# A change to a kernel

A Trainium2 kernel in raw Bass. Each change is traced through the code before it is run; then its result is given, and at the end why.

## The inputs

From the reference program:

~~~python
D_MODEL = 1024
BATCH = 1
SEQ = 256
DEPTH = 2
DEC_BATCH = 8
DEC_SEQ = 1
PAST_LEN = 2048
PAGE_SIZE = 128
POOL_WIDTH = D_MODEL // 2
POOL_WINDOWS = (2, 4, 8, 16)
POOL_GROUPS = len(POOL_WINDOWS)
POOL_GROUP_DIM = POOL_WIDTH // POOL_GROUPS
POOL_BUF = max(POOL_WINDOWS) - 1
RET_HEADS = 8
RET_HEAD_DIM = 64
RET_WIDTH = RET_HEADS * RET_HEAD_DIM
RET_CHUNK = 128
ROPE_THETA = 10000.0
MIX_WIDTH = POOL_WIDTH + RET_WIDTH
IN_WIDTH = POOL_WIDTH + 4 * RET_WIDTH
D_FF = 2816
N_EXPERTS = 8
TOP_K = 2
D_FF_EXPERT = 1408
N_DENSE = (DEPTH + 1) // 2
N_MOE = DEPTH // 2
PLE_DIM = 256
NORM_EPS = 1e-6
kernel_name = "hymba_pool_retention_moe_step"
_drawn_inputs = setup_inputs
def setup_inputs(seed: int = 0) -> dict:
    key = jax.random.key(seed)
    ks = jax.random.split(key, 24)
    f32 = jnp.float32
    nrm = lambda k, s, sc: jax.random.normal(k, s, f32) * sc
    return {
        "x_prompt": nrm(ks[0], (BATCH, SEQ, D_MODEL), 1.0),
        "x_sample": nrm(ks[1], (DEC_BATCH, DEC_SEQ, D_MODEL), 1.0),
        "state_pool": nrm(ks[2], (DEPTH, DEC_BATCH, POOL_BUF, POOL_WIDTH), 1.0),
        "state_ret": nrm(ks[3], (DEPTH, DEC_BATCH, RET_HEADS, RET_HEAD_DIM, RET_HEAD_DIM), 0.5),
        "p_prompt": nrm(ks[4], (DEPTH, BATCH, SEQ, PLE_DIM), 1.0),
        "p_sample": nrm(ks[5], (DEPTH, DEC_BATCH, DEC_SEQ, PLE_DIM), 1.0),
        "norm1": 1.0 + nrm(ks[6], (DEPTH, D_MODEL), 0.05),
        "w_in": nrm(ks[7], (DEPTH, D_MODEL, IN_WIDTH), D_MODEL ** -0.5),
        "w_pool": nrm(ks[8], (DEPTH, POOL_GROUPS, POOL_GROUP_DIM, POOL_GROUP_DIM), POOL_GROUP_DIM ** -0.5),
        "pool_scale": 1.0 + nrm(ks[9], (DEPTH, POOL_WIDTH), 0.1),
        "w_o": nrm(ks[10], (DEPTH, MIX_WIDTH, D_MODEL), MIX_WIDTH ** -0.5),
        "norm2": 1.0 + nrm(ks[11], (DEPTH, D_MODEL), 0.05),
        "ffn_w_gate": nrm(ks[12], (N_DENSE, D_MODEL, D_FF), D_MODEL ** -0.5),
        "ffn_w_up": nrm(ks[13], (N_DENSE, D_MODEL, D_FF), D_MODEL ** -0.5),
        "ffn_w_down": nrm(ks[14], (N_DENSE, D_FF, D_MODEL), D_FF ** -0.5),
        "moe_router": nrm(ks[15], (N_MOE, D_MODEL, N_EXPERTS), D_MODEL ** -0.5),
        "moe_w_gate": nrm(ks[16], (N_MOE, N_EXPERTS, D_MODEL, D_FF_EXPERT), D_MODEL ** -0.5),
        "moe_w_up": nrm(ks[17], (N_MOE, N_EXPERTS, D_MODEL, D_FF_EXPERT), D_MODEL ** -0.5),
        "moe_w_down": nrm(ks[18], (N_MOE, N_EXPERTS, D_FF_EXPERT, D_MODEL), D_FF_EXPERT ** -0.5),
        "w_ple": nrm(ks[19], (DEPTH, PLE_DIM, D_MODEL), PLE_DIM ** -0.5),
        "w_ple_gate": nrm(ks[20], (DEPTH, D_MODEL, D_MODEL), D_MODEL ** -0.5),
        "final_norm": 1.0 + nrm(ks[21], (D_MODEL,), 0.05),
    }
def setup_inputs(seed=0):
    import zlib
    import numpy as np
    out = dict(_drawn_inputs(seed))
    spreads = {}
    factors = {}
    for name, (base, spread) in spreads.items():
        noise = np.random.default_rng([zlib.crc32(name.encode()), seed]).standard_normal(out[name].shape)
        drawn = base * np.exp(spread * noise) if base else spread * noise
        out[name] = __import__('jax').numpy.asarray(drawn.astype(out[name].dtype))
    for name, factor in factors.items():
        out[name] = (out[name] * factor).astype(out[name].dtype)
    return out
~~~

## The kernel

This version passes the check below. Parts that the changes do not touch are left out, as marked.

~~~python
from contextlib import ExitStack
import numpy as np
import concourse.bass as bass
from concourse import mybir
F32 = mybir.dt.float32
F32R = mybir.dt.float32r
I32 = mybir.dt.int32
ALU = mybir.AluOpType
ACT = mybir.ActivationFunctionType
AX_X = mybir.AxisListType.X
P = 128
D = 1024
DC = D // P
NP = 256
NS = 8
T = NP + NS
DEPTH = 2
POOL_W = 512
PC = POOL_W // P
WINDOWS = (2, 4, 8, 16)
BUF = 15
HEADS, HD = 8, 64
RC = 512 // P
FF = 2816
NE = 8
# ... lines 26 to 29 left out
CAP = 96
CH = 128
STEPS = ((0, 512), (512, 512), (1024, 384))
PAD = 16
# ... lines 34 to 49 left out
def constants():
# ... lines 51 to 61 left out
    half = HD // 2
# ... lines 63 to 74 left out
    own = 2 * np.arange(RC)[None, :] + (p[:, None] // HD)
# ... lines 76 to 136 left out
U_MIX, A_MIX, F_MIX = [0], [0], [0]
# ... lines 138 to 173 left out
def ring(sizes, room, fresh=-1):
    at, taken, out = 0, [], []
    for k, n in enumerate(sizes):
        if at + n > room or k == fresh:
            at = 0
        last = max((i for i, (a, b) in enumerate(taken) if a < at + n and at < b), default=-1)
# ... lines 180 to 203 left out
def chunk_table():
# ... lines 205 to 211 left out
    for l in range(DEPTH):
        for j in range(len(W_IN)):
            unit(U_MIX[l] + j, [A_MIX[l] + 2 * j, A_MIX[l] + 2 * j + 1])
# ... lines 215 to 223 left out
PARTS_AT = {0: 0, 1: 8, 2: 16, 3: 24, 5: 32}
SQUARES_AT = {1: 0, 3: 8, 4: 16, 6: 24}
GAIN = {0: 0, 1: 2, 3: 1}
NORM_STAGE = {(0, "norm2"): 1, (1, "norm1"): 3, (2, "norm1"): 6}
NORM_ORDER = {(0, "norm1"): 0} | {k: i + 1 for i, k in enumerate(NORM_STAGE)}
# ... lines 229 to 237 stand in the diff
LANES = {"o0": 2, "o1": 2, "S": 2, "va": RC}
SIDE, FULL = {}, {}
_at = _full = 0
for _l in range(DEPTH):
    for _group in AFTER + [LAST[_l]]:
        for _s in _group:
            SIDE[_l, _s] = _at
            _at += 1
            _full += LANES.get(_s, 1)
            FULL[_l, _s] = _full
    for _s, _last in [("sc00", "sc01"), ("sc10", "sc11")] + [(f"rb{_c}", f"rb{RC - 1}") for _c in range(RC)]:
        FULL[_l, _s] = FULL[_l, _last]
SIDE[DEPTH, "norm1"] = _at
FULL[DEPTH, "norm1"] = _full + 1
# ... lines 252 to 270 left out
def program(nc, t):
    with ExitStack() as ctx:
        at = [16512]
# ... lines 274 to 288 left out
        xh = place("xh", [P, DC, T], F32R)
        xl = place("xl", [P, DC, T], F32R)
# ... lines 291 to 300 left out
        qk = place("qk", [P, 2, RC, T])
# ... lines 302 to 309 left out
        S = place("S", [P, NS, RC, HD])
        kv_at = at[0]
        vb = [place("vb0", [P, NS // 2, RC, HD], F32, ple_at), place("vb1", [P, NS // 2, RC, HD])]
# ... lines 313 to 387 left out
        bank = [ctx.enter_context(nc.psum_tensor(f"bank{i}", [P, 512], F32)) for i in range(8)]
# ... lines 389 to 396 left out
        side_full, side_free = sem("side_full"), sem("side_free")
        part_hi, part_lo, sq_ready, ss_added = sem("part_hi"), sem("part_lo"), sem("sq_ready"), sem("ss_added")
        std_ready = sem("std_ready")
        zeroed, cosed, roped, silu_g = sem("zeroed"), sem("cosed"), sem("roped"), sem("silu_g")
# ... lines 401 to 409 left out
        xt_hi, y_ready, trow_in = sem("xt_hi"), sem("y_ready"), sem("trow_in")
        pick_ready, rgv_ready, rg_full, rg_ready = sem("pick_ready"), sem("rgv_ready"), sem("rg_full"), sem("rg_ready")
# ... lines 412 to 422 left out
        swapped, v_out, vb_in = [sem("swapped0"), sem("swapped1")], sem("v_out"), [sem("vb_in0"), sem("vb_in1")]
        kv_ready, sbd_ready = sem("kv_ready"), sem("sbd_ready")
# ... lines 425 to 428 left out
            return const[0:rows, a:a + n]
        ident, mean = C("ident"), C("mean")
        decay = C("decay").rearrange("p (a c n) -> p a c n", a=2, c=RC)
        xi = C("xi").rearrange("p (c n) -> p c n", c=RC)
        wsel = C("wsel", NS * BUF).rearrange("p (g b) -> p g b", g=PC)
# ... lines 434 to 440 stand in the diff
        def h_final(eng, stage, m):
            if stage == 0:
                eng.wait_ge(gains_in, 16)
                eng.wait_ge(x_in[m // 2], 16)
            else:
# ... lines 446 to 457 left out
        def unit_half(x, u, half, at=LOW_AT):
            n = COLS[u] // 2
            return x[:, at[u] + half * n:at[u] + (half + 1) * n]
# ... lines 461 to 464 left out
        v_rows = nc.dram_tensor("v_rows", [2, NS, RC * HD], F32, kind="Internal").ap()
# ... lines 466 to 477 left out
        def _(sp):
            def load(u, src, n):
# ... lines 480 to 483 left out
                sp.dma_start(raw[:, LOW_AT[u]:LOW_AT[u] + n], src).then_inc(raw_landed[i % LANDINGS], 16)
            def load_rows(u, src):
# ... lines 486 to 491 left out
                sp.dma_start(dst, src.rearrange("(k p) w -> p k w", p=P)).then_inc(raw_landed[i % LANDINGS], 16)
# ... lines 493 to 495 left out
            def first_rows(half, landed):
# ... lines 497 to 499 left out
                src = t["w_in_rows"][half * n * P:(half + 1) * n * P, 0:w]
                sp.dma_start(dst, src.rearrange("(k p) w -> p k w", p=P)).then_inc(landed, 16)
# ... lines 502 to 537 left out
            sp.wait_ge(side_free, SIDE_MOE)
            with sp.If(sp.value_load(flag[0:1, 0:1], min_val=0, max_val=2 * T) > 0):
                with sp.Fori(0, NE) as e:
                    gate, up, down = (t[name][0][bass.ds(e, 1)].rearrange("a k w -> (a k) w")
                                      for name in ("moe_w_gate", "moe_w_up", "moe_w_down"))
                    for i in range(EC + DC):
                        for a, src in enumerate((gate, up) if i < EC else (down,)):
# ... lines 545 to 548 left out
                            sp.dma_start(dst, src[:, c * P:(c + 1) * P].rearrange("(k p) w -> p k w", p=P)).then_inc(o_landed[a], 16)
# ... lines 550 to 555 left out
        def _(pe):
# ... lines 557 to 563 left out
            def chunk(at, n, u, k, w, m, xhi, xlo, row_ready=None):
                if at >= 4:
                    pe.wait_ge(acc_free, n - 3)
                out = bank[at % 4][:, 0:T]
# ... lines 568 to 572 left out
                        pe.wait_ge(ready, before + (kc + 1))
                    mm = weights_first(out, H[:, kc, m * P:(m + 1) * P], L[:, kc, m * P:(m + 1) * P],
                                       xhi[:, kc, :], xlo[:, kc, :], kc == 0, kc == k - 1)
                return mm
            def unit_pair(u, n, xhi, xlo, row_ready=None, between=None):
# ... lines 578 to 585 stand in the diff
                L = unit_lo(u).rearrange("p (k w) -> p k w", k=DC)
                for half in range(2):
                    pe.wait_ge(lo_ready if half else first_lo, u + 1)
                    for k in range(4 * half, 4 * half + 4):
                        if u == 0:
                            pe.wait_ge(part_lo, k + 1)
                        for m in range(2):
                            own = slice(m * P, (m + 1) * P)
                            mm = weights_first(bank[2 * u + m][:, 0:T], H[:, k, own], L[:, k, own], xh[:, k, :], xl[:, k, :],
# ... lines 595 to 597 left out
                    if u and half == 0:
                        side_step(0, "norm1")
            def two_chunks(u, n, xhi, xlo, before):
# ... lines 601 to 603 left out
                for k in range(DC):
                    pe.wait_ge(part_lo, before + k + 1)
                    for c in range(2):
                        own = slice(c * P, (c + 1) * P)
                        mm = weights_first(bank[(n + c) % 4][:, 0:T], H[:, k, own], L[:, k, own], xhi[:, k, :], xlo[:, k, :],
# ... lines 609 to 611 left out
            def four_chunks(u, n, before, norm, norm_after):
                for first_row, rows in ((0, 6), (6, 2)):
                    for c in range(4):
# ... lines 615 to 619 left out
                        own = slice(c % 2 * P, (c % 2 + 1) * P)
# ... lines 621 to 627 left out
                        elif c == norm_after:
                            side_step(*norm)
            def feed_forward():
                four_chunks(U_FF[0], A_FF[0], PARTS_AT[1], (0, "norm2"), 1)
                for half in range(2):
                    n = Count(half)
                    for i, (kind, _, w, a, _) in enumerate(PART):
# ... lines 635 to 638 left out
                        for m in range(w):
                            down = kind == "down"
                            mm = chunk(n.chunk + a + m, n.chunk + (a + m), n.unit + i, EC if down else DC, w * P, m,
                                       fh if down else xh, fl if down else xl,
# ... lines 643 to 649 left out
                    chunk(A_PLE[l] + m, A_PLE[l] + m, u, 2, D, m, ph, pl).then_inc(acc_full if m < DC - 1 else unit_used, 1)
            def logits(chunks):
                i = SIDE[1, "lg"]
                pe.wait_ge(side_free, i - 3)
                for c in chunks:
# ... lines 655 to 666 stand in the diff
                i = SIDE[l, name]
                if i >= 4:
                    pe.wait_ge(side_free, i - 3)
                b = bank[side_bank(l, name)]
                if name in ("norm1", "norm2"):
# ... lines 672 to 685 left out
                elif name[:2] in ("kt", "vt"):
                    blk = int(name[2])
                    if name[0] == "k":
                        pe.wait_ge(roped, 2 * (l + 1))
                    else:
                        pe.wait_ge(acc_free, A_MIX[l] + 12)
                    for c in range(RC):
                        src = qk[:, 1, c, :] if name[0] == "k" else v[:, c, :]
                        mm = pe.transpose(b[:, c * P:(c + 1) * P], src[:, blk * CH:(blk + 1) * CH], ident)
                elif name == "vs":
                    pe.wait_ge(const_in, 64)
                    pe.wait_ge(acc_free, A_MIX[l] + 12)
                    for c in range(RC):
                        mm = pe.transpose(b[0:NS, c * P:(c + 1) * P], v[:, c, NP:T], ident)
                elif name[:2] == "sc":
                    pe.wait_ge(side_free, i + 1 - 3)
                    blk = int(name[2]) * CH
                    pe.wait_ge(roped, 2 * (l + 1))
                    for c in range(RC):
                        for hp in range(2):
# ... lines 706 to 708 left out
                            if c == RC - 1 and hp == 0:
                                mm.then_inc(side_full, 1)
                elif name == "win":
                    pe.wait_ge(layer_in, 64 * (l + 1))
                    for g in range(PC):
                        mm = pe.matmul(b[:, g * NS:(g + 1) * NS], buf[:, g * P:(g + 1) * P], wsel[:, g, :],
                                       start=True, stop=True)
                elif name == "S":
                    pe.wait_ge(side_free, SIDE[l, "kt1"] + 1)
                    for blk in range(2):
                        for c in range(RC):
                            for a in range(2):
                                at = (blk * RC + c) * HD
                                d = c * P + a * HD
                                mm = pe.matmul(b[a * HD:(a + 1) * HD, at:at + HD], kz[:, blk, d:d + HD], vrow[:, blk, c, a, :],
                                               start=True, stop=True)
                                if blk and c == RC - 1 and a == 0:
                                    mm.then_inc(side_full, 1)
                elif name in ("o0", "o1"):
                    blk = int(name[1])
                    pe.wait_ge(side_free, max(SIDE[l, f"sc{blk}1"], SIDE[l, f"vt{blk}"]) + 1)
# ... lines 730 to 732 left out
                    for c in range(RC):
                        for a in range(2):
                            mm = pe.matmul(b[a * HD:(a + 1) * HD, c * CH:(c + 1) * CH], vrow[:, blk, c, a, :], sc[:, a, c, :],
                                           start=True, stop=not blk)
                            if not blk and c == RC - 1 and a == 0:
                                mm.then_inc(side_full, 1)
                        if blk:
                            for a in range(2):
                                own = slice(a * HD, (a + 1) * HD)
# ... lines 742 to 749 stand in the diff
                elif name == "tail":
                    pe.wait_ge(acc_free, A_MIX[l] + 16)
                    for g in range(PC):
                        mm = pe.transpose(b[0:BUF + NS, g * P:(g + 1) * P], upad[:, g, PAD + NP - BUF:PAD + T], ident)
# ... lines 754 to 757 left out
                elif name[:2] == "mu":
                    pe.wait_ge(side_free, SIDE[l, "o1"] + 1)
                    mm = pe.matmul(b[:, 0:T], C("hmean"), o[:, int(name[2]), :], start=True, stop=True)
                elif name == "va":
                    pe.wait_ge(osq_ready, RC * (l + 1))
                    for c in range(RC):
                        mm = pe.matmul(b[c * LANE:(c + 1) * LANE, 0:T], C("hvar"), osq[:, c, :], start=True, stop=True)
                        if c < RC - 1:
                            mm.then_inc(side_full, 1)
                elif name[:2] == "rb":
                    pe.wait_ge(side_free, SIDE[l, "va"] + 1)
                    lane = slice(int(name[2]) * LANE, int(name[2]) * LANE + 2)
# ... lines 770 to 772 left out
                elif name == "lt":
                    pe.wait_ge(side_free, SIDE[1, "lg"] + 1)
# ... lines 775 to 798 left out
                mm.then_inc(side_full, 1)
# ... lines 800 to 840 left out
            def scatter(e, m):
                b = bank[scatter_bank(e, m)]
                last = e == NE - 1
# ... lines 844 to 852 left out
                own = slice(m * P, (m + 1) * P)
# ... lines 854 to 880 left out
            def down(e, i):
# ... lines 882 to 896 left out
                for half in range(2):
                    b = bank[y_bank(e) + half][0:CAP, :]
                    own = slice(half * 512, (half + 1) * 512)
# ... lines 900 to 903 left out
            def experts():
# ... lines 905 to 909 left out
                for kind, e in PHASES:
                    for i in range(GU_UNITS if kind == "gu" else DOWN):
                        if kind == "gu":
                            gate_up(e, i)
                            if e == 0 and i in FIRST_GATHER_AFTER:
                                g = FIRST_GATHER_AFTER[i]
                                pe.wait_ge(xe_lo, g - 1)
                                pe.wait_ge(side_free, SIDE[1, "tr3"] + 1)
# ... lines 918 to 924 left out
                            if e == 1 and i in FIRST_HID_AFTER:
# ... lines 926 to 928 left out
                                elif s == 1:
                                    pe.wait_ge(side_free, SIDE_MOE)
# ... lines 931 to 981 left out
                        mm = pe.matmul(bank[0][:, 0:T], owt[:, 0, k * P:(k + 1) * P], ohid[:, k, :],
                                       start=(k == 0), stop=(k == EC - 1))
                    mm.then_inc(o_used, 1)
            for l in range(DEPTH):
                if l:
# ... lines 987 to 996 stand in the diff
                for first_row in (0, PC):
                    for m in range(4):
                        u, n = U_WO[l] + m // 2, A_WO[l] + m
                        H = unit_hi(u).rearrange("p (k w) -> p k w", k=DC)
                        L = unit_lo(u).rearrange("p (k w) -> p k w", k=DC)
                        own = slice(m % 2 * P, (m % 2 + 1) * P)
# ... lines 1003 to 1005 left out
                        for k in range(first_row, first_row + PC):
                            if k < PC and m == 0:
                                pe.wait_ge(side_free, SIDE[l, f"wp{k}"] + 1)
                            if k >= PC and m == 0:
                                pe.wait_ge(mix_lo, RC * l + k - PC + 1)
                            mm = weights_first(bank[n % 4][:, 0:T], H[:, k, own], L[:, k, own], mh[:, k, :], ml[:, k, :],
# ... lines 1012 to 1014 left out
                        elif m == 2:
                            for c in range(RC):
                                side_step(l, f"rb{c}")
                for j in range(2, 4):
                    unit_pair(U_WO[l] + j, A_WO[l] + 2 * j, mh, ml)
                    if l and j == 2:
                        logits(range(4))
                        for name in ("tr0", "tr2", "tr4"):
                            side_step(1, name)
                if l:
                    for name in LAST[1][3:-1]:
# ... lines 1026 to 1048 left out
        def _(act):
            def hi(u):
# ... lines 1051 to 1054 left out
                act.activation(unit_hi(u), unit_raw(u), ACT.Copy).then_inc(hi_ready, 1)
# ... lines 1056 to 1058 left out
            def part(stage, m):
                dst = xh if stage in GAIN else mh
                scale = gains[:, GAIN[stage], m:m + 1] if stage in GAIN else 1.0
                act.activation(dst[:, m, :], h[:, m, :], ACT.Copy, scale=scale).then_inc(part_hi, 1)
# ... lines 1063 to 1101 left out
            def silu_g_part(l, c):
                act.wait_ge(acc_free, A_MIX[l] + 16 + c + 1)
                act.activation(sg[:, c, :], sg[:, c, :], ACT.Silu).then_inc(silu_g, 1)
# ... lines 1105 to 1121 left out
            def gathered(p, i, b):
# ... lines 1123 to 1126 left out
                else:
                    act.activation(xeh[:, i % 2 * 4:i % 2 * 4 + 4, i // 2, :],
                                   b[:, 0:4 * CAP].rearrange("p (c s) -> p c s", c=4), ACT.Copy).then_inc(xe_hi, 1)
            def hid_hi(e, s, b):
                n = STEPS[s][1] // P
                at = hid_slot(e, 4 * s)
                act.wait_ge(tr_full, hid_turn(e, s) + 1)
                act.activation(hh[:, at:at + n, :].rearrange("p c s -> p (c s)"), b[:, 0:n * CAP],
                               ACT.Copy).then_inc(hh_ready, 1)
            def silu_gate(e):
                act.wait_ge(rg_ready, e // 2 + 1)
                act.wait_ge(unit_used, U_FF[1] + MOE_AT["gu", e] + GU_UNITS - 2)
                for s, (lo, n) in enumerate(STEPS):
                    act.activation(hid[0:CAP, lo:lo + n], bank[s][0:CAP, 0:n], ACT.Silu,
                                   scale=rgs[0:CAP, e // 2 % 2, e % 2, 0:1]).then_inc(sgate_ready, 1)
            def y_out_hi(e):
# ... lines 1143 to 1146 left out
                for half in range(2):
                    act.activation(dst[0:CAP, half * 512:(half + 1) * 512], bank[y_bank(e) + half][0:CAP, :], ACT.Copy,
                                   scale=rgs[0:CAP, e // 2 % 2, e % 2, 1 + e:2 + e]).then_inc(y_hi, 1)
            def experts():
                for i in range(2):
                    gathered(0, i, bank[6 + i])
                for kind, e in PHASES:
                    for i in range(GU_UNITS if kind == "gu" else DOWN):
                        split_next(U_FF[1] + MOE_AT[kind, e] + i)
                        if kind == "gu":
                            if e == 0 and i in FIRST_GATHER_AFTER:
                                g = FIRST_GATHER_AFTER[i]
                                gathered(0, g, bank[6 + g % 2])
                                if g == STEPS_IN - 1:
                                    act.wait_ge(dm_ready, 1)
                                    act.activation(w1[:, :], dm[:, :], ACT.Sigmoid)
                                    act.activation(w2[:, :], dm[:, :], ACT.Sigmoid, scale=-1.0).then_inc(sig_ready, 1)
# ... lines 1164 to 1180 left out
            def hi_half(u, half):
                act.wait_ge(raw_landed[LANDING[u]] if u or half else top_in, 16)
                act.activation(unit_half(whi, u, half, HIGH_AT), unit_half(raw, u, half),
                               ACT.Copy).then_inc(hi_ready if half else first_hi, 1)
# ... lines 1185 to 1199 left out
            for l in range(DEPTH):
                for j in range(10):
                    ahead(U_MIX[l] + j)
                    if j == 0:
                        norm(l, "norm1")
                    if j == 7:
                        act.wait_ge(layer_in, 64 * (l + 1))
# ... lines 1207 to 1224 stand in the diff
                for g in range(PC):
# ... lines 1226 to 1232 stand in the diff
                for c in range(RC):
                    act.wait_ge(side_free, SIDE[l, f"rb{c}"] + 1)
                    act.activation(mh[:, PC + c, :], og[:, c, :], ACT.Copy).then_inc(mix_hi, 1)
                act.wait_ge(s_ready, 2 * (l + 1))
                act.activation(ph[:, :, :].rearrange("p a n -> p (a n)"), pin[:, :, :].rearrange("p a n -> p (a n)"),
                               ACT.Copy).then_inc(ple_hi, 1)
                for j in range(4):
# ... lines 1240 to 1243 left out
                    if l and j == 2:
                        act.wait_ge(state_out, 128)
                        act.activation(upperr[:, :], C("upper"), ACT.Copy).then_inc(upper_ready, 1)
# ... lines 1247 to 1250 left out
                if l:
# ... lines 1252 to 1254 left out
                    act.wait_ge(side_full, FULL[1, "rt"])
# ... lines 1256 to 1258 left out
                    act.activation(rs[0:NS, 2:3], b[0:NS, 2:3], ACT.Sqrt, bias=C("eps", NS)).then_inc(rowstd, 1)
# ... lines 1260 to 1266 left out
                    act.wait_ge(side_free, SIDE_MOE)
                    with act.If(act.value_load(flag[0:1, 0:1], min_val=0, max_val=2 * T) > 0):
# ... lines 1269 to 1275 left out
                        for m in range(DC):
                            act.activation(mh[:, m, :], h[:, m, :], ACT.Copy).then_inc(o_mh, 1)
# ... lines 1278 to 1297 left out
        def _(dve):
            steps = 0
            def step(ins):
                nonlocal steps
                steps += 1
                ins.then_inc(dve_step, 1)
# ... lines 1304 to 1344 left out
            def side(l, name):
                dve.wait_ge(side_full, FULL[l, name])
                return bank[side_bank(l, name)]
            def side_step(l, name):
                if name in ("norm1", "norm2"):
                    dve.wait_ge(std_ready, NORM_ORDER[l, name] + 1)
                    dve.reciprocal(rstd[:, :], rstd[:, :]).then_inc(side_free, 1)
                    dve.wait_ge(side_free, SIDE[l, name] + 1)
                    return
                b = side(l, name)
                if name[:2] == "kt":
                    last = dve.tensor_tensor(kz[:, int(name[2]), :].rearrange("p (a d) -> p a d", a=HEADS),
                                             b[:, :].rearrange("p (a d) -> p a d", a=HEADS),
                                             C("zeta").unsqueeze(2).to_broadcast([P, HEADS, HD]), ALU.mult)
                elif name[:2] == "vt":
                    last = dve.tensor_copy(vrow[:, int(name[2]), :, :, :].rearrange("p c a e -> p (c a e)"), b[:, :])
                elif name == "vs":
                    dve.wait_ge(zeroed, 4 * (l + 1))
                    src = b[0:NS, :].rearrange("p (c a e) -> p c a e", c=RC, a=2)
                    dve.tensor_copy(vsm[:, :, :], v[:, :, NP:T]).then_inc(vsm_ready, 1)
                    dve.tensor_copy(vs2[0:NS, :, :], src[:, :, 0, :])
                    last = dve.tensor_copy(vs2[32:32 + NS, :, :], src[:, :, 1, :])
                elif name[:2] == "sc":
                    hp = int(name[3])
                    last = dve.tensor_tensor(sc[:, hp, :, :], b[:, :].rearrange("p (c n) -> p c n", c=RC),
                                             decay[:, hp, :, :], ALU.mult)
                elif name == "win":
                    dve.wait_ge(acc_free, A_MIX[l] + 16)
                    last = dve.tensor_tensor(wsum[:, :, PAD + NP:], b[:, 0:PC * NS].rearrange("p (g s) -> p g s", g=PC),
                                             upad[:, :, PAD + NP:], ALU.add)
                elif name == "S":
                    dve.wait_ge(zeroed, 4 * (l + 1))
                    half = RC * HD
                    first_half = b[:, 0:half].rearrange("p (c e) -> p c e", c=RC)
                    for hp in range(2):
                        rows = slice(hp * HD, (hp + 1) * HD)
                        last = dve.tensor_copy(sbd[rows, :, rows], first_half[rows, :, :])
                    last.then_inc(sbd_ready, 1)
                    step(dve.tensor_tensor(s2[:, :, :], first_half, C("gchunk").unsqueeze(2).to_broadcast([P, RC, HD]), ALU.mult))
                    last = dve.tensor_tensor(s2[:, :, :], s2[:, :, :], b[:, half:2 * half].rearrange("p (c e) -> p c e", c=RC),
                                             ALU.add)
# ... lines 1386 to 1400 stand in the diff
                elif name[:2] == "wp":
                    g = int(name[2])
                    dve.wait_ge(mix_hi, 8 * l + g + 1)
                    last = dve.scalar_tensor_tensor(out=ml[:, g, :], in0=b[:, 0:T], scalar=pscale[:, l, g:g + 1],
                                                    in1=mh[:, g, :].bitcast(F32), op0=ALU.mult, op1=ALU.subtract)
                elif name[:2] == "mu":
                    c = int(name[2])
                    if c == 0:
                        dve.wait_ge(side_free, SIDE[l, "o1"] + 1)
                    last = dve.tensor_tensor(oc[:, c, :], o[:, c, :], b[:, 0:T], ALU.subtract)
                elif name == "va":
                    dve.wait_ge(stdv_ready, l + 1)
                    last = dve.reciprocal(rvar[:, :], rvar[:, :])
                elif name[:2] == "rb":
                    c = int(name[2])
                    dve.wait_ge(og_ready, RC * l + c + 1)
                    dve.tensor_tensor(og[:, c, :], og[:, c, :], b[:, 0:T], ALU.mult).then_inc(side_free, 1)
# ... lines 1418 to 1420 left out
                last.then_inc(side_free, 1)
            def rope(l, a):
# ... lines 1423 to 1426 left out
                dve.tensor_tensor(qk[:, a, :, :], qk[:, a, :, :], qs[:, :, :], ALU.add).then_inc(roped, 1)
# ... lines 1428 to 1431 left out
            def z_chunk(l, c):
                n = A_MIX[l] + c
                chunk_full(dve, n)
                part, i = divmod(c, 4)
                dst = (qk[:, 0, i, :], qk[:, 1, i, :], v[:, i, :], upad[:, i, PAD:PAD + T], sg[:, i, :])[part]
                if part == 1:
                    dve.scalar_tensor_tensor(out=dst, in0=bank[n % 4][:, 0:T], scalar=float(HD) ** -0.5, in1=rstd[:, :],
                                             op0=ALU.mult, op1=ALU.mult).then_inc(acc_free, 1)
                else:
                    dve.tensor_tensor(dst, bank[n % 4][:, 0:T], rstd[:, :], ALU.mult).then_inc(acc_free, 1)
            def pool_diff(l, g):
                dve.wait_ge(wsummed, PC * l + g + 1)
                dve.wait_ge(side_free, SIDE[l, "win"] + 1)
# ... lines 1445 to 1460 left out
            def token_lo(i):
# ... lines 1462 to 1465 left out
                dve.tensor_tensor(xtl[0:w, j, half * 512:(half + 1) * 512], b[0:w, :],
                                  xth[0:w, j, half * 512:(half + 1) * 512].bitcast(F32), ALU.subtract).then_inc(side_free, 1)
# ... lines 1468 to 1476 left out
            def route():
                dve.tensor_copy(lgs[:, :], side(1, "lg")[0:NE, 0:T]).then_inc(side_free, 1)
                dve.wait_ge(moe_zeroed, 5)
                b = side(1, "lt")
                for j, w in BLK:
                    last = dve.tensor_copy(r["lg"][0:w, j, :], b[0:w, j * NE:(j + 1) * NE])
# ... lines 1483 to 1557 left out
            def hid_lo(e, s, b):
                n = STEPS[s][1] // P
                at = hid_slot(e, 4 * s)
# ... lines 1561 to 1572 left out
            def y_out_lo(e):
# ... lines 1574 to 1579 left out
                for half in range(2):
                    own = slice(half * 512, (half + 1) * 512)
# ... lines 1582 to 1589 left out
            def experts():
                for i in range(2):
                    gathered(0, i, bank[6 + i])
                for kind, e in PHASES:
                    for i in range(GU_UNITS if kind == "gu" else DOWN):
                        split_next(U_FF[1] + MOE_AT[kind, e] + i)
                        if kind == "gu":
# ... lines 1597 to 1601 left out
                            if e == 0 and i == FIRST_RG_AFTER:
                                slot_values(0, bank[6])
                                dve.tensor_copy(flag[:, :], side(1, "over")[0:1, 0:1]).then_inc(side_free, 1)
# ... lines 1605 to 1654 left out
            for half in range(2):
                lo_half(1, half)
            for l in range(DEPTH):
                for j in range(10):
                    ahead(U_MIX[l] + j)
# ... lines 1660 to 1676 stand in the diff
                    if j == 6:
                        dve.tensor_tensor(qxi[:, :, :], qk[:, 0, :, CH:2 * CH], xi, ALU.mult).then_inc(qxi_ready, 1)
                for name in AFTER[10]:
                    side_step(l, name)
                mix_part(l, RC - 1)
# ... lines 1682 to 1740 left out
        def _(pool):
            steps = 0
            def step(ins):
                nonlocal steps
                steps += 1
                ins.then_inc(pool_step, 1)
# ... lines 1747 to 1804 left out
            for l in range(DEPTH):
# ... lines 1806 to 1813 left out
                for a in range(2):
                    pool.wait_ge(acc_free, A_MIX[l] + 4 * a + 4)
                    qs = (sg, o)[a]
                    for row in range(0, P, 32):
                        other = row + 32 if row % HD == 0 else row - 32
                        pool.dma_start(qs[row:row + 32, :, :].rearrange("p c n -> p (c n)"),
                                       qk[other:other + 32, a, :, :].rearrange("p c n -> p (c n)")).then_inc(swapped[a], 16)
                    if a == 1:
                        pool.dma_start(S[:, :, :, :], t["state_ret"][l]).then_inc(layer_in, 16)
# ... lines 1823 to 1830 left out
                pool.wait_ge(roped, 2 * l + 1)
                pool.wait_ge(zeroed, 4 * (l + 1))
                pool.wait_ge(cosed, 2 * (l + 1))
                for a in range(2):
                    rows = slice(a * HD, (a + 1) * HD)
                    pool.tensor_copy(qm[rows, :, :, a], qk[rows, 0, :, NP:T].rearrange("p c s -> p s c")).then_inc(qm_ready, 1)
                    pool.wait_ge(qm_ready, 2 * l + a + 1)
                pool.wait_ge(roped, 2 * (l + 1))
                pool.tensor_tensor(qkp[:, :, :], qk[:, 0, :, NP:T], qk[:, 1, :, NP:T], ALU.mult).then_inc(qkp_ready, 1)
                pool.wait_ge(side_free, SIDE[l, "vs"] + 1)
                for a in range(2):
                    pool.dma_start(v_rows[a], vs2[32 * a:32 * a + NS, :, :].rearrange("p c e -> p (c e)")).then_inc(v_out, 16)
                pool.wait_ge(v_out, 32 * (l + 1))
                for half in range(2):
                    for a in range(2):
                        pool.dma_start(vb[half][a * HD:(a + 1) * HD, :, :, :].rearrange("p s c e -> p (s c e)"),
                                       v_rows[a, 4 * half:4 * half + 4].rearrange("s x -> (s x)").partition_broadcast(HD)
                                       ).then_inc(vb_in[half], 16)
                pool.wait_ge(side_full, FULL[l, "vt1"])
                wtmp = sq[:, :, :].rearrange("p a n -> p (a n)")
                pool.wait_ge(acc_free, A_MIX[l] + 16)
                for g in range(PC):
                    src, width = upad[:, g, :], 1
                    to_tmp = g % 2 == 1
                    while width < WINDOWS[g]:
                        dst = wtmp if to_tmp else wsum[:, g, :]
                        a = 2 * width - 1
                        ins = pool.tensor_tensor(dst[:, a:PAD + NP], src[:, a:PAD + NP], src[:, a - width:PAD + NP - width],
                                                 ALU.add)
                        width *= 2
                        if width == WINDOWS[g]:
                            ins.then_inc(wsummed, 1)
                            pool.wait_ge(wsummed, PC * l + g + 1)
# ... lines 1864 to 1872 stand in the diff
                pool.dma_start(t["new_ret_prompt"][l, 0].rearrange("(c a) d e -> (a d) c e", a=2), s2[:, :, :]).then_inc(state_out, 16)
                pool.wait_ge(s_ready, 2 * (l + 1))
                pool.dma_start(t["new_ret_sample"][l], S[:, :, :, :]).then_inc(state_out, 16)
                pool.wait_ge(side_free, SIDE[l, "tail"] + 1)
                pool.dma_start(t["new_pool_prompt"][l, 0], utail[0:BUF, :]).then_inc(state_out, 16)
                pool.dma_start(t["new_pool_sample"][l][:, BUF - 1, :], utail[BUF:BUF + NS, :]).then_inc(state_out, 16)
                for c in range(RC):
                    pool.wait_ge(side_free, SIDE[l, f"mu{c}"] + 1)
# ... lines 1881 to 1892 left out
                if l == 0:
                    pool.dma_start(summed[0:T, :], t["zeros"]).then_inc(sum_clear, 16)
                    pool.wait_ge(side_free, SIDE[0, "norm2"] + 1)
# ... lines 1896 to 1954 left out
~~~

## The check

Each version is built for the chip and then run in the instruction-level simulator with its race detector on. The run must end, and the outputs must be finite and agree with the reference within bounds. A version can fail by a data race, a semaphore race, a deadlock, NaN or inf, wrong values, a read of memory that it has not written, or a refusal by the build. The simulator fills memory that was never written with NaN and refuses most reads of bytes that still belong to an earlier tile.

## Change 1, to the kernel above

~~~diff
--- before.py
+++ after.py
@@ -229,9 +229,10 @@
 AFTER = [["norm1"], [], [], [], [], [],
          ["vs", "vt0", "vt1"],
          ["sc00", "sc01", "kt0", "kt1", "win", "o0", "sc10", "sc11"],
-         ["S", "tail", "qS", "qk", "o1"],
-         [f"mu{c}" for c in range(RC)] + ["wp0", "wp1", "wp2", "wp3"],
+         ["qS0", "S", "tail"],
+         ["qS1", "qk", "o1"] + [f"mu{c}" for c in range(RC)] + ["wp0", "wp1", "wp2", "wp3"],
          ["va"] + [f"rb{c}" for c in range(RC)]]
+AMID = {8: 1, 9: 3}
 ROPE_AFTER = {4: 0, 5: 1}
 LAST = (["norm2"], ["tr0", "tr2", "tr4", "lg", "lt", "tr5", "rt", "pos", "tr1", "tr3", "over"])
 TOKEN_ORDER = (0, 2, 4, 5, 1, 3)
@@ -434,7 +435,7 @@
         def side_bank(l, name):
             if name == "over":
                 return 7
-            return 4 + (SIDE[l, name] - (l == 1 and name in LAST[1])) % 4
+            return 4 + (SIDE[l, name] - (SIDE[1, "tr0"] if l == 1 and name in LAST[1] else 0)) % 4
         def chunk_full(eng, n):
             by_unit, count = CHUNK_FULL[n]
             eng.wait_ge(unit_used if by_unit else acc_full, count)
@@ -578,8 +579,8 @@
                 pe.wait_ge(lo_ready, u + 1)
                 chunk(n, n, u, DC, 256, 0, xhi, xlo, row_ready).then_inc(acc_full, 1)
                 if between is not None:
-                    for name in AFTER[9]:
-                        side_step(between, name)
+                    for name in AFTER[between[1]][:AMID[between[1]]]:
+                        side_step(between[0], name)
                 chunk(n + 1, n + 1, u, DC, 256, 1, xhi, xlo).then_inc(unit_used, 1)
             def first_pair(u):
                 H = unit_hi(u).rearrange("p (k w) -> p k w", k=DC)
@@ -655,12 +656,13 @@
                     pe.wait_ge(hg_ready, c + 1)
                     mm = pe.matmul(bank[side_bank(1, "lg")][0:NE, 0:T], wr[:, c, :], hg[:, c, :], start=(c == 0), stop=(c == DC - 1))
                 return mm
-            def state_products(l, b):
+            def state_products(l, half, b):
                 pe.wait_ge(s_decayed, RC * (l + 1))
                 pe.wait_ge(qm_ready, 2 * (l + 1))
-                for s in range(NS):
+                for n in range(NS // 2):
+                    s = half * (NS // 2) + n
                     for c in range(RC):
-                        a = 2 * (s * RC + c)
+                        a = 2 * (n * RC + c)
                         mm = pe.matmul(b[0:HD, a:a + 2], S[:, s, c, :], qm[:, s, c, :], start=True, stop=True)
                 return mm
             def side_step(l, name):
@@ -742,8 +744,8 @@
                                 mm = pe.matmul(b[own, c * CH:(c + 1) * CH], sbd[:, c, own], qxi[:, c, :], start=False, stop=True)
                                 if c == RC - 1 and a == 0:
                                     mm.then_inc(side_full, 1)
-                elif name == "qS":
-                    mm = state_products(l, b)
+                elif name[:2] == "qS":
+                    mm = state_products(l, int(name[2]), b)
                 elif name == "qk":
                     pe.wait_ge(qkp_ready, l + 1)
                     mm = pe.matmul(b[:, 0:RC * NS], C("hmean"), qkp[:, :, :].rearrange("p c s -> p (c s)"), start=True, stop=True)
@@ -987,10 +989,10 @@
                     four_chunks(U_MIX[1], A_MIX[1], PARTS_AT[3], (1, "norm1"), 2)
                 for j in range(10):
                     if j > 1:
-                        unit_pair(U_MIX[l] + j, A_MIX[l] + 2 * j, xh, xl, between=l if j == 9 else None)
+                        unit_pair(U_MIX[l] + j, A_MIX[l] + 2 * j, xh, xl, between=(l, j) if j in AMID else None)
                     elif l == 0:
                         first_pair(j)
-                    for name in AFTER[j] if j < 9 else ():
+                    for name in AFTER[j][AMID.get(j, 0):]:
                         if name not in ("norm1", "sc01", "sc11"):
                             side_step(l, name)
                 side_step(l, "va")
@@ -1207,18 +1209,17 @@
                         for c in range(RC):
                             act.activation(S[:, :, c, :], S[:, :, c, :], ACT.Copy,
                                            scale=C("gamma")[:, c:c + 1]).then_inc(s_decayed, 1)
-                    if j == 8:
-                        silu_g_part(l, 0)
-                        silu_g_part(l, 1)
-                for half in range(2):
-                    act.wait_ge(vb_in[half], 32 * (l + 1))
-                    act.wait_ge(roped, 2 * (l + 1))
-                    for b in range(NS // 2):
-                        for c in range(RC):
-                            at = NP + NS // 2 * half + b
-                            ins = act.activation(vb[half][:, b, c, :], vb[half][:, b, c, :], ACT.Copy, scale=qk[:, 1, c, at:at + 1])
-                    ins.then_inc(kv_ready, 1)
-                silu_g_part(l, 2)
+                    if j >= 8:
+                        half = j - 8
+                        act.wait_ge(vb_in[half], 32 * (l + 1))
+                        act.wait_ge(roped, 2 * (l + 1))
+                        for b in range(NS // 2):
+                            for c in range(RC):
+                                at = NP + NS // 2 * half + b
+                                ins = act.activation(vb[half][:, b, c, :], vb[half][:, b, c, :], ACT.Copy, scale=qk[:, 1, c, at:at + 1])
+                        ins.then_inc(kv_ready, 1)
+                        silu_g_part(l, 2 * half)
+                        silu_g_part(l, 2 * half + 1)
                 for c in range(RC):
                     act.wait_ge(side_free, SIDE[l, f"mu{c}"] + 1)
                     act.activation(osq[:, c, :], oc[:, c, :], ACT.Square).then_inc(osq_ready, 1)
@@ -1226,7 +1227,6 @@
                     act.wait_ge(side_full, FULL[l, f"wp{g}"])
                     act.activation(mh[:, g, :], bank[side_bank(l, f"wp{g}")][:, 0:T], ACT.Copy,
                                    scale=pscale[:, l, g:g + 1]).then_inc(mix_hi, 1)
-                silu_g_part(l, 3)
                 act.activation(warm[:, :], C("eps", 1), ACT.Sqrt)
                 act.wait_ge(side_full, FULL[l, "va"])
                 act.activation(rvar[:, :], bank[side_bank(l, "va")][:, 0:T], ACT.Sqrt, bias=C("eps")).then_inc(stdv_ready, 1)
@@ -1386,15 +1386,16 @@
                 elif name in ("o0", "o1"):
                     a = int(name[1]) * CH
                     last = dve.tensor_copy(o[:, :, a:a + CH], b[:, :].rearrange("p (c n) -> p c n", c=RC))
-                elif name == "qS":
-                    src = b[0:HD, 0:2 * NS * RC].rearrange("p (s c a) -> p a c s", s=NS, c=RC)
-                    dve.tensor_copy(o[0:HD, :, NP:T], src[:, 0, :, :])
-                    last = dve.tensor_copy(o[HD:P, :, NP:T], src[:, 1, :, :])
+                elif name[:2] == "qS":
+                    src = b[0:HD, 0:NS * RC].rearrange("p (s c a) -> p a c s", s=NS // 2, c=RC)
+                    own = slice(NP + int(name[2]) * (NS // 2), NP + (int(name[2]) + 1) * (NS // 2))
+                    dve.tensor_copy(o[0:HD, :, own], src[:, 0, :, :])
+                    last = dve.tensor_copy(o[HD:P, :, own], src[:, 1, :, :])
                 elif name == "qk":
                     dve.wait_ge(vsm_ready, l + 1)
                     step(dve.scalar_tensor_tensor(out=qkv[:, :, :], in0=b[:, 0:RC * NS].rearrange("p (c s) -> p c s", c=RC),
                                                   scalar=float(HD), in1=vsm[:, :, :], op0=ALU.mult, op1=ALU.mult))
-                    dve.wait_ge(side_free, SIDE[l, "qS"] + 1)
+                    dve.wait_ge(side_free, SIDE[l, "qS1"] + 1)
                     last = dve.tensor_tensor(o[:, :, NP:T], o[:, :, NP:T], qkv[:, :, :], ALU.add)
                 elif name == "tail":
                     last = dve.tensor_copy(utail[:, :], b[0:BUF + NS, :])
@@ -1660,17 +1661,16 @@
                     if j == 0:
                         side_step(l, "norm1")
                     z_chunk(l, 2 * j)
-                    if j < 9:
-                        z_chunk(l, 2 * j + 1)
-                    for name in AFTER[j]:
+                    for name in AFTER[j][:AMID.get(j, 0)]:
+                        side_step(l, name)
+                    z_chunk(l, 2 * j + 1)
+                    for name in AFTER[j][AMID.get(j, 0):]:
                         if name == "norm1":
                             continue
                         side_step(l, name)
                         if name == "tail":
                             for g in range(PC):
                                 pool_diff(l, g)
-                    if j == 9:
-                        z_chunk(l, 2 * j + 1)
                     if j in ROPE_AFTER:
                         dve.wait_ge(const_in, 64)
                         rope(l, ROPE_AFTER[j])
@@ -1864,9 +1864,9 @@
                         else:
                             step(ins)
                         src, to_tmp = dst, not to_tmp
-                pool.wait_ge(side_full, FULL[l, "qS"])
                 for half in range(2):
                     own = slice(4 * half, 4 * half + 4)
+                    pool.wait_ge(side_full, FULL[l, f"qS{half}"])
                     pool.wait_ge(kv_ready, 2 * l + half + 1)
                     pool.tensor_tensor(S[:, own, :, :], S[:, own, :, :], vb[half][:, :, :, :], ALU.add).then_inc(s_ready, 1)
                 pool.wait_ge(side_free, SIDE[l, "S"] + 1)
~~~

### Trace

1. The hunks, in order:
- `AFTER`: `qS` becomes `qS0` (group 8, first) and `qS1` (group 9, first). `qk` and `o1` move to group 9. `AMID = {8: 1, 9: 3}` is new.
- `side_bank`: the offset for `LAST[1]` becomes `SIDE[1, "tr0"]`; banks 4 to 7.
- `unit_pair`: a prefix of `AFTER` is issued between its two chunks.
- `state_products`: takes `half`, 32 PSUM columns.
- PE `side_step`: dispatches on `qS`.
- PE main loop: passes `between=(l, j)`, then issues the rest of `AFTER[j]`.
- ACT: vb scaling half 0 at j=8, half 1 at j=9, two silu parts after each; the late `silu_g_part(l, 3)` goes.
- DVE `qS`: copies half the sample columns of `o`; `qk` waits for `qS1`.
- DVE main loop: prefix, odd chunk, suffix.
- Pool: the `side_full` wait is per half of `S`.

2. Side numbering, layer 0. norm1 0; vs, vt0, vt1 1-3; sc00 4, sc01 5, kt0 6, kt1 7, win 8, o0 9, sc10 10, sc11 11; qS0 12, S 13, tail 14; qS1 15, qk 16, o1 17; mu 18-21; wp 22-25; va 26; rb 27-30; norm2 31. Layer 1 starts at 32, so rb3 is 62 and tr0 is 63. `FULL` takes one increment for each `qS` half through `LANES.get(_s, 1)`. Each half ends in the common `mm.then_inc(side_full, 1)` and `last.then_inc(side_free, 1)`. Both counters agree with the numbering.

3. Do PE and DVE take the steps in the same order? PE at j=8: chunk 16, qS0, chunk 17, S, tail. DVE at j=8: z16, `AFTER[8][:1]` = qS0, z17, S, tail and the pool_diffs. PE at j=9: chunk 18, qS1, qk, o1, chunk 19, mu, wp, then va. DVE: z18, qS1, qk, o1, z19, mu, wp, then `AFTER[10]`. For j=5, `AMID.get(j, 0)` is 0, the prefix is empty, and both chunks precede the side steps as before. The old `if j < 9` guard on PE is gone, and the suffix `AFTER[9][3:]` is issued exactly once. The orders match.

4. Bank reuse inside the ring: step i waits for `side_free >= i - 3`, so steps 0 to i-4 are freed. For qS0, i=12, the wait is 9 and bank 4 was last used by step 8. For o1, i=17, the wait is 14 and bank 5 was last used by S, step 13. Layer 1 norm1, i=32, bank 4: wait 29 covers step 28. Plain modulo indexing keeps this valid through rb3.

5. Is the seam at tr0 safe? tr0 is 63 in bank 4, and the last user of bank 4 is rb1, step 60. The wait `side_free >= 60` covers only steps 0 to 59, so on its own it does not cover rb1. However, tr0 is issued at j=2 of the W_O loop. Before that, PE has executed `pe.wait_ge(mix_lo, RC * l + k - PC + 1)` up to k=7, and `logits` has executed `pe.wait_ge(side_free, i - 3)` with i=66, which is 63. That covers every step through rb3. lg lands in bank 4+3=7, tr2 in 5, tr4 in 6. The old formula gave tr0=61, offset 1, also bank 4, and the following ones the same, so the fixed banks of the experts (`bank[6 + i]`) meet the same neighbours. The seam closes.

6. The final norm `(DEPTH, "norm1")` is not under the offset. Old index 72 gave bank 4; new index 74 gives bank 6. Could a bank 6 user among the experts overlap it? `scatter_bank`, `y_bank` and the norm branch are left out. Its PE wait is `side_free >= 71`, which says nothing of a scatter. The norm depends on squares of the final `h` (`SQUARES_AT[6]`), hence on scatter results being added, but whether it starts only after all eight parts is in left-out lines. This stays a residual risk with no printed fault.

7. qS operands. For half 1, n=3, c=3: s=7, a=2*(12+3)=30, columns 30:32, inside the bank. DVE reads `b[0:HD, 0:32]`, split as s=4, c=4, a=2; `src[:, 0]` is [64, 4, 4] in (c, s), matching `o[0:HD, :, own]`, with `own` 256:260 or 260:264. Each product is one `start=True` matmul on its own columns. The Trainium skill's PSUM page says a first matmul clears bits, not data, so the neighbouring products survive.

8. Early write of `o` at qS0. The RoPE swap target was `o` for a=1, consumed by `rope(l, 1)` on DVE at j=5; o0 already writes `o` in group 7. mu reads it only after `pe.wait_ge(side_free, SIDE[l, "o1"] + 1)`, 18 in layer 0, which counts qS0, qS1, qk and o1. qk's add waits for `SIDE[l, "qS1"] + 1`, 16, so both halves' last copies are complete; the upper and lower copies of one step are issued in order on the same strict FIFO queue, with the incrementing one last. Those sample columns are all written before mu.

9. Pool against PE on `S`. Half 0 writes `S[:, 0:4]` after `FULL[l, "qS0"]`, while qS1 may be reading `S[:, 4:8]`: disjoint bytes. Half 1 waits for `FULL[l, "qS1"]`. The ACT decay of `S` precedes both, since PE waits `s_decayed` before qS0. `kv_ready` thresholds 2l+1 and 2l+2 match one increment per half on ACT. Nothing printed uses the first `s_ready` alone: ACT and the output DMA wait for `2 * (l + 1)`. The PE step named S writes only its bank and reads kz and vrow.

10. Can ACT block a cycle? At j=8 it waits `vb_in[0] >= 32 * (l + 1)`. That comes from Pool after vs (group 6), roped and v_out, which need DVE and PE only through j=6. `ahead(U_MIX[l] + 8)` has already been issued. Silu parts 0 and 1 wait acc_free A+17 and A+18; z17 follows qS0. qS0 needs `s_decayed`, issued by ACT at j=7, and `qm_ready` from Pool before its vb loads. No cycle.

11. At j=9 silu part 3 waits A+20, that is z19, after qS1, qk and o1. qk needs `qkp_ready`, which Pool gives before the vb loads. o1 needs S (step 13) freed, which DVE does after z17; its left-out waits at 730-732 stand unchanged. None of these needs ACT past `ahead(9)` as far as printed. DVE tail is followed by pool_diff, waiting `wsummed`; Pool raises it before it reaches the qS0 wait. wp then waits for ACT's `mix_hi`, after osq, which needs only mu, issued after z19. No cycle appears.

12. Does the silu move disturb `sg`? Parts 2 and 3 wait for z18 and z19, the writers of `sg[:, 2]` and `sg[:, 3]`, and `silu_g` is still raised in order 0, 1, 2, 3. vb half 0 is scaled before silu 0, with no shared buffer shown. The PLE area under `vb0` is still guarded on ACT by `s_ready >= 2 * (l + 1)`.

13. Weighing. The riskiest new access is Pool's add into `S[:, 0:4]` while state products of the other half run. It is closed by `pool.wait_ge(side_full, FULL[l, f"qS{half}"])` and disjoint slices. The side order, counts, banks and operands all agree. What remains is the final norm's move from bank 4 to 6, with its neighbours left out; should that fail, it would be as a race. The forecast is a pass.

Verdict before the run: it passes the check (chance of passing: 80 in 100).

### Result

The version passed the check. It also gave the right result on a Trainium2 chip.

## Why change 1 passed

A near version failed with a data race:

~~~text
PsumBankConflict: PSUM bank conflict (core 0): PE WRITE(bank6) and the earlier DVE READ(bank6) both use PSUM bank 6, partitions 0-31, and nothing orders them: the earlier instruction is DVE instruction #421 and engine PE is only synchronized with DVE instructions through #420.
Prior Instruction I-9932 : DVE TensorTensor wait:S[xt_hi]>=5 out=[dt.float32r@xtl_105_set+512:[[3072, 128], [1, 512]]] in=[dt.float32@bank6_set:[[512, 128], [1, 512]], dt.float32@xth_104_set+512:[[3072, 128], [1, 512]]] op=AluOpType.subtract  update:S[side_free]++1
[cut]
~~~

From that version to this one:

~~~diff
--- before.py
+++ after.py
@@ -436,5 +436,5 @@
             if name == "over":
                 return 7
-            return 4 + (SIDE[l, name] - (l == 1 and name in LAST[1])) % 4
+            return 4 + (SIDE[l, name] - (SIDE[1, "tr0"] if l == 1 and name in LAST[1] else 0)) % 4
         def chunk_full(eng, n):
             by_unit, count = CHUNK_FULL[n]
~~~

The change could most easily break at the shift of side numbers. Splitting `qS` adds one step per layer, so `tr0` moves from 61 to 63. With the old offset of 1, `tr0` would go from bank 4 to bank 6, and `tr1` (71) from bank 4 to bank 6. The new line subtracts `SIDE[1, "tr0"]`, so `tr0`, `tr2`, `tr4` and `lg` again take banks 4, 5, 6 and 7, and `tr1` and `tr3` take 4 and 5. Every router step keeps its old bank beside code that names banks outright, such as `bank[6 + i]`.

The near version differs only in that line. Its message names a DVE subtract that reads bank 6 and writes `xtl` at +512 after `xt_hi` reaches 5. That fits token step 1, fifth in `TOKEN_ORDER`, which is `tr1`, in bank 6 only under the old offset. PE then writes bank 6 while synchronized one DVE instruction short. The PE instruction is cut from the message; it is likely an early expert write placed in bank 6. The deciding rule comes from the message, and the PSUM page agrees: two engines on one bank and quadrant need ordering.

The trace in hindsight. The forecast was right. Step 5 decided it: it found `tr0` in bank 4 under both formulas and tied that to `bank[6 + i]`. It did not work out the old offset on the new numbers, which puts `tr1` in bank 6, and step 13 named Pool's add into `S` as the riskiest access instead. Step 6 rested on left-out lines: the final norm does move from bank 4 (72) to bank 6 (74), and the pass settles that doubt for this schedule. Step 11 left the waits of `o1` unseen, and step 12 left the PLE area partly unseen; the run raised nothing there.

To carry over. When a change adds steps to a ring whose bank comes from the step number modulo 4, recompute the bank of every later step that neighbours code with fixed bank numbers, under both the old and the new offset.
